# A change to a kernel

A Trainium2 kernel in Tile. Each change is traced through the code before it is run; then its result is given, and at the end why.

## The inputs

From the reference program:

~~~python
D_MODEL = 1024
BATCH = 1
SEQ = 256
DEPTH = 1
CONV_W = D_MODEL
CONV_K = 3
M_HEADS = 8
M_V = D_MODEL
M_DV = M_V // M_HEADS
M_DK = M_DV // 2
M_QK = M_HEADS * M_DK
QK_CONV_K = 4
CHUNK = 64
P_HEADS = 8
N_KEYS = 128
N_EXPERTS = N_KEYS * N_KEYS
P_TOPK = 16
P_DQ = 256
P_DKH = P_DQ // 2
P_BLOCK = 128
EPS = 1e-6
_IN_SIZES = (CONV_W, CONV_W, CONV_W, M_QK, M_QK, M_V, M_V, M_HEADS, M_HEADS, D_MODEL, D_MODEL)
IN_WIDTH = sum(_IN_SIZES)
SPLIT_IDX = tuple(int(s) for s in np.cumsum(_IN_SIZES)[:-1])
HEAD_DIM = 64
N_ATTN_HEADS = 8
ATTN_WIDTH = N_ATTN_HEADS * HEAD_DIM
LRU_WIDTH = D_MODEL - ATTN_WIDTH
N_LRU_BLOCKS = 8
LRU_BLOCK = LRU_WIDTH // N_LRU_BLOCKS
MIX_WIDTH = ATTN_WIDTH + LRU_WIDTH
IN_WIDTH_2 = 3 * ATTN_WIDTH + 2 * LRU_WIDTH
CONV_WIDTH = 4
LRU_C = 8.0
D_FF = 4 * D_MODEL
BLOCK_Q = 128
_drawn_inputs = setup_inputs
def setup_inputs(seed=0):
    out = dict(first_inputs(seed))
    for name, value in second_inputs(seed + 1).items():
        if name != "x":
            out[name + "_2"] = value
    return out
def setup_inputs(seed=0):
    import zlib
    import numpy as np
    out = dict(_drawn_inputs(seed))
    spreads = {}
    factors = {'norm1_pre': 2.814,
     'norm1_post': 3.609,
     'b_igate': 64.0,
     'mh_norm_w': 6.229,
     'norm2_post': 8.0,
     'norm1_g_2': 4.39,
     'conv_b_2': 6.39,
     'b_rg_2': 37.788,
     'b_ig_2': 31.492,
     'q_norm_g_2': 8.0,
     'k_norm_g_2': 8.0,
     'norm2_g_2': 9.342}
    for name, (base, spread) in spreads.items():
        noise = np.random.default_rng([zlib.crc32(name.encode()), seed]).standard_normal(out[name].shape)
        drawn = base * np.exp(spread * noise) if base else spread * noise
        out[name] = __import__('jax').numpy.asarray(drawn.astype(out[name].dtype))
    for name, factor in factors.items():
        out[name] = (out[name] * factor).astype(out[name].dtype)
    return out
~~~

## The kernel

This version passes the check below. Parts that the changes do not touch are left out, as marked.

~~~python
from contextlib import ExitStack
import numpy as np
import concourse.bass as bass
import concourse.tile as tile
from concourse import mybir
from concourse._compat import with_exitstack
F32 = mybir.dt.float32
F32R = mybir.dt.float32r
F16 = mybir.dt.float16
I32 = mybir.dt.int32
U32 = mybir.dt.uint32
AF = mybir.ActivationFunctionType
ALU = mybir.AluOpType
AX = mybir.AxisListType
PSUM = bass.MemoryType.PSUM
D, S, H, NE, TK = 1024, 256, 8, 128, 16
EPS = 1e-6
# ... lines 18 to 26 stand in the diff
F1 = 10
F3 = 2
LB = ('', ())
KO = 3
F2 = 10
KA = 0
KB = 2
NZ, NR, NW, ZR, NX, NY = (7, 1.7, 1.5, 50, 1.05, 1.05)
GROUPS = [(0, 1), (1, 2), (2, 4), (4, 8)]
RUNS = [(a, 16 // (lo + 1)) for lo, hi in GROUPS for a in range(lo, hi)]
NC50 = sum(n for _, n in RUNS) + 8
COLS = {}
_at = 0
for _n, _w in [("n1pre", 8), ("n1post", 8), ("n2pre", 8), ("n2post", 8), ("bada", 48), ("wca", 24), ("wcqk", 32),
               ("mhw", 8), ("n12", 8), ("n22", 8), ("wc2", 16), ("bc2", 4), ("brg", 4), ("big", 4), ("lam", 4),
               ("qg", 1), ("kg", 1), ("bif", 1), ("c", 8)]:
    COLS[_n] = (_at, _w)
    _at += _w
NCOL = _at
CST = {}
NCST = {}
for _t, _l in {"a": [("ident", 128), ("e2", 142), ("sel2", 16)], "b": [("mneg", 128), ("eh", 47), ("dup", 40), ("sel", 8)],
               "c": [("mneg2", 128), ("tri", 128)]}.items():
    _at = 0
    for _n, _w in _l:
        CST[_n] = (_t, _at, _w)
        _at += _w
    NCST[_t] = _at
def constants():
# ... lines 56 to 60 left out
    at("ident")[:] = np.eye(128)
# ... lines 62 to 73 left out
    i16 = np.repeat(np.arange(128), TB)[None, :].repeat(128, 0).astype(np.float16)
    start, size = np.zeros(16), np.zeros(16)
    start[1:8] = np.cumsum([n for _, n in RUNS])[:7]
    start[8:] = sum(n for _, n in RUNS) + np.arange(8)
    size[1:] = np.diff(start)
    pick = np.stack([start, size, np.arange(16)]).repeat(4, 1)[None].repeat(128, 0).astype(np.float16)
    return c, np.ascontiguousarray(i16), pick.reshape(128, 3 * 64)
class Banks:
# ... lines 82 to 84 left out
    def __getitem__(self, at):
        _, j, s = at
        return self.t[j // 2][:, j % 2, s]
@with_exitstack
def body(ctx: ExitStack, tc: tile.TileContext, a: dict):
    nc = tc.nc
    V, A, G, T, SY = nc.vector, nc.scalar, nc.gpsimd, nc.tensor, nc.sync
# ... lines 92 to 103 left out
    col = cp.tile([128, NCOL], F32, name="col")
    epsc = cp.tile([128, 1], F32, name="epsc")
    ones = cp.tile([128, 128], F32, name="ones")
    def C(n, i=None, w=128):
        t, o, ww = CST[n]
        return cst[t][:, o:o + ww] if i is None else cst[t][:, o + i * w:o + i * w + w]
    def K(n, j=0):
        o, _ = COLS[n]
        return col[:, o + j:o + j + 1]
    def KS(n):
        o, w = COLS[n]
        return col[:, o:o + w]
    def load(src):
        raw = sp.tile([128, 2048], F32, tag="raw", name="raw", bufs=3)
        d = SY.dma_start(out=raw, in_=src)
        if len(first) < 3:
            first.append(tc.keep_in_program_order(d))
        return raw
    first = []
    sps = [sp] * 3
    def split(raw, on=V, by=A):
        sps.append(sps.pop(0))
        n = sps.count(sps[0])
        wh = sps[0].tile([128, 1024], F32R, tag="wh", name="wh", bufs=n)
        wl = sps[0].tile([128, 1024], F32R, tag="wl", name="wl", bufs=n)
        by.copy(wh, raw) if by is A else by.tensor_copy(wh, raw)
        last = on.tensor_sub(wl, raw, wh)
        if on is V:
            low_part[:] = [last]
        return wh, wl
    low_part = []
    def chunks(src, blocks, ready=(), late={}, pool_=()):
        at = 0
        for b in blocks:
            raw = ready[b] if b < len(ready) else load(src[b])
            for i in range(2):
                half_ = raw[:, i * 1024:(i + 1) * 1024]
                by, ins = late.get(at, (A, None))
                with tc.issue_after(ins.ins) if ins else ExitStack():
                    made = split(half_, G if at in pool_ else V, by)
                at += 1
                yield made
    def mm3(ps, w, x, start=False, stop=False, skip=False):
        (wh, wl), (xh, xl) = w, x
        n = xl.shape[-1]
        T.matmul(ps, lhsT=wh, rhs=xh, start=start, stop=False, skip_group_check=skip)
        T.matmul(ps[:, :n], lhsT=wh, rhs=xl, start=False, stop=False, skip_group_check=skip)
        return T.matmul(ps, lhsT=wl, rhs=xh, start=False, stop=stop, skip_group_check=skip)
# ... lines 152 to 156 left out
    def wide(ws, out, ps_tile, xh, xl, scale=None):
        ps = [ps_tile() for _ in range(2)]
        for i in range(2):
            wh, wl = next(ws)
# ... lines 161 to 167 left out
        for t in range(2):
            if scale is None:
                o = out(t)
                A.copy(o, ps[t].rearrange("p (a n) -> p a n", n=o.shape[-1]))
            else:
                A.activation(out(t), ps[t], AF.Copy, scale=scale[:, t:t + 1])
    def gemms(pss, ws, xh, xl, n=256, at={}, outer=0):
        for k in range(8):
            for ps, (wh, wl) in zip(pss, ws):
# ... lines 177 to 180 left out
        def low(ps, wl, k):
            return T.matmul(ps, lhsT=wl[:, k * 128:(k + 1) * 128], rhs=xh[:, k, :n], start=False, stop=k == 7)
        for k in range(outer):
# ... lines 184 to 186 left out
            with tc.issue_after(last.ins) if k in at else ExitStack():
                for ps, (_, wl) in zip(pss, ws):
                    last = low(ps, wl, k)
        with tc.issue_after(last.ins):
            for ps, (_, wl) in zip(pss, ws):
                for k in range(outer, 8):
                    last = low(ps, wl, k)
# ... lines 194 to 200 left out
    def acc_tok(acc, *steps, first=False, last=False, then=lambda t, c: None):
        for t in range(2):
            ts_ = slice(t * 128, (t + 1) * 128)
            for c in range(2):
                cs = slice(c * 512, (c + 1) * 512)
                for n, ((wh, wl), (xh, xl)) in enumerate(steps):
                    T.matmul(acc[t][c], lhsT=xh[:, ts_], rhs=wh[:, cs], start=first and n == 0, stop=False)
                    T.matmul(acc[t][c], lhsT=xl[:, ts_], rhs=wh[:, cs], start=False, stop=False)
                    T.matmul(acc[t][c], lhsT=xh[:, ts_], rhs=wl[:, cs], start=False, stop=last and n == len(steps) - 1)
                then(t, c)
    def split_act(hi, lo, src, scale=None):
        if scale is None:
            A.copy(hi, src)
            V.tensor_sub(lo, src, hi)
        else:
            A.activation(hi, src, AF.Copy, scale=scale)
            V.scalar_tensor_tensor(out=lo, in0=src, scalar=scale, in1=hi.bitcast(F32), op0=ALU.mult, op1=ALU.subtract)
    def rsqrt(pool_, ss, scale, eps, n=128):
        s = sp.tile([128, 256], F32, tag="rs", name="rs", bufs=1)
        r = pool_.tile([128, 256], F32, tag="rr", name="rr", bufs=1)
        A.activation(s[:n], ss, AF.Sqrt, bias=eps, scale=scale)
        V.reciprocal(r[:n], s[:n])
        return r
    def table(name):
        tc.keep_in_program_order(A.preload_act_table_set(name))
    def presum(pool_, src, n=8, on=V):
        total = sp.tile([128, 256], F32, tag="rs", name="total", bufs=1)
        A.activation(total, src[:, 0, :], AF.Square)
        for j in range(1, n):
            sq = pool_.tile([128, 256], F32, tag="sq", name="sq", bufs=4)
            A.activation(sq, src[:, j, :], AF.Square)
# ... lines 232 to 234 left out
    def squares(pool_, ps, src, total, n=8):
        T.matmul(ps, lhsT=ones, rhs=total, start=True, stop=n == 8)
        for j in range(n, 8):
            sq = pool_.tile([128, 256], F32, tag="sq", name="sq", bufs=4)
            last = A.activation(sq, src[:, j, :], AF.Square)
            T.matmul(ps, lhsT=ones, rhs=sq, start=False, stop=j == 7)
        return last if n < 8 else None
    def sums(pool_, ps, src, total, n=8):
        last = None
        for j in range(n - 1 if n else 0, 8):
            sq = total
            if j >= n:
                sq = pool_.tile([128, 256], F32, tag="sq", name="sq", bufs=4)
                last = A.activation(sq, src[:, j, :], AF.Square)
            for t in range(2):
                mm = T.matmul(ps[:, 256 + t:257 + t], lhsT=sq[:, t * 128:(t + 1) * 128], rhs=ones[:, 0:1],
                              start=j == max(n - 1, 0) and t == 0, stop=j == 7, skip_group_check=True)
        return last, mm
    def fill(ps, n, after=None):
        with tc.issue_after(after.ins) if after else ExitStack():
            for _ in range(n):
                T.matmul(ps[:, :128], lhsT=ones, rhs=ones, start=True, stop=True)
    def norm(pool_, ps, spare=None, after=None, n=(0, 0)):
        c = pool_.tile([128, 4], F32, tag="rc", name="rc", bufs=1)
        root = A.activation(c[:, 0:2], ps[:, 256:258], AF.Sqrt, bias=epsc, scale=1.0 / D)
# ... lines 260 to 262 left out
        for t in range(2):
            mm = T.matmul(ps[:, t * 128:(t + 1) * 128], lhsT=c[:, 2 + t:3 + t].to_broadcast([128, 128]), rhs=C("ident"),
                          start=t == 0, stop=t == 1, skip_group_check=True)
# ... lines 266 to 268 left out
        return r, mm, root, inv, A.copy(r, ps[:, :256])
    def scaled(src, gain, hh, hl, j):
        A.activation(hh[:, j, :256], src[:, j, :], AF.Copy, scale=gain[:, j:j + 1])
        V.scalar_tensor_tensor(out=hl[:, j, :256], in0=src[:, j, :], scalar=gain[:, j:j + 1],
                               in1=hh[:, j, :256].bitcast(F32), op0=ALU.mult, op1=ALU.subtract)
    def biased(u, bias, hh, hl, j):
        A.activation(hh[:, j, :256], u, AF.Identity, bias=bias[:, j:j + 1])
        return V.scalar_tensor_tensor(out=hl[:, j, :256], in0=u, scalar=bias[:, j:j + 1], in1=hh[:, j, :256].bitcast(F32),
                               op0=ALU.add, op1=ALU.subtract)
    def modulated(pool_, src, r, gain, bias, hh, hl):
        for j in range(8):
            u = pool_.tile([128, 256], F32, tag="u", name="u", bufs=2)
            V.scalar_tensor_tensor(out=u, in0=src[:, j, :], scalar=gain[:, j:j + 1], in1=r, op0=ALU.mult, op1=ALU.mult)
            last = biased(u, bias, hh, hl, j)
        return last
    def norm_tokens(acc, yt, rt):
        def ended(t, c):
# ... lines 286 to 289 left out
            A.activation(rt[:, t, 3:4], rt[:, t, 2:3], AF.Sqrt, bias=epsc, scale=1.0 / D)
            V.reciprocal(rt[:, t, 4:5], rt[:, t, 3:4])
            A.activation(yt[:, t, 0:512], acc[t][0], AF.Copy, scale=rt[:, t, 4:5])
            V.tensor_scalar(out=yt[:, t, 512:1024], in0=acc[t][1], scalar1=rt[:, t, 4:5], scalar2=None, op0=ALU.mult)
        return ended
    def turn_and_add(yt, turned, gain, then, n):
        for t in range(2):
            ts_ = slice(t * 128, (t + 1) * 128)
            for j in range(8):
                T.transpose(turned[t][j // 4][:, j % 4 * 128:j % 4 * 128 + 128], yt[:, t, j * 128:(j + 1) * 128],
                            C("ident"))
            if t == 0:
                fill(mmt(), n)
            for j in range(8):
                V.scalar_tensor_tensor(out=x[:, j, ts_], in0=turned[t][j // 4][:, j % 4 * 128:j % 4 * 128 + 128],
                                       scalar=gain[:, j:j + 1], in1=x[:, j, ts_], op0=ALU.mult, op1=ALU.add)
# ... lines 306 to 308 left out
    def advance(gens, n=1):
        due[0] += n
        for _ in range(int(due[0])):
# ... lines 312 to 336 left out
    ada = cp.tile([128, 48], F32, name="ada")
    prm = cp.tile([128, 32], F32, name="prm")
    lru = cp.tile([128, 17], F32, name="lru")
    def lru_constants(pool_):
        lam = KS("lam")
        sv = pool_.tile([128, 8, 4], F32, name="sv")
        V.scalar_tensor_tensor(out=sv[:, 0, :], in0=lam, scalar=-1.0, in1=lam, op0=ALU.mult, op1=ALU.min)
# ... lines 344 to 355 left out
        V.tensor_scalar(out=sv[:, 7, :], in0=lam, scalar1=-1.0, scalar2=0.0, op0=ALU.mult, op1=ALU.max)
        V.scalar_tensor_tensor(out=sv[:, 7, :], in0=sv[:, 6, :], scalar=2.0, in1=sv[:, 7, :], op0=ALU.mult, op1=ALU.add)
        V.tensor_scalar_mul(lru[:, 0:4], sv[:, 7, :], 2.0)
        V.tensor_scalar_mul(lru[:, 13:17], sv[:, 7, :], -4.0)
        V.tensor_scalar_mul(lru[:, 4:8], KS("brg"), 0.5)
        V.tensor_scalar_mul(lru[:, 8:12], KS("big"), 0.5)
        V.tensor_mul(lru[:, 12:13], K("qg"), K("kg"))
        V.tensor_scalar_mul(lru[:, 12:13], lru[:, 12:13], 0.125)
    with ExitStack() as p1:
        f8 = pool("f8", stack=p1)
        m1 = pool("m1", stack=p1)
        sps.append(pool("sp1", stack=p1))
        crow = m1.tile([128, 1024], F32, name="crow")
        cc = m1.tile([128, 8], F32, name="ccol")
        tc.keep_in_program_order(SY.dma_start(out=cc, in_=a["c"]))
        A.dma_start(out=col, in_=a["cols"])
        A.dma_start(out=cst["a"], in_=a["ca"])
        def slot_of(name, slot, dt=F32):
            return f8.tile([128, 2080], dt, tag=f"s{slot}", name=name)
        def big(name, slot, dt=F32):
            return slot_of(name, slot, dt)[:, :2048].rearrange("p (j n) -> p j n", j=8)
        def product(raw, j):
            scr = m1.tile([128, 1024], F32, tag="adas", name="scr", bufs=1)
            return V.scalar_tensor_tensor(out=scr, in0=raw, scalar=0.5, in1=crow, op0=ALU.mult, op1=ALU.mult,
                                          accum_out=ada[:, j:j + 1])
        def adapt():
            for b in range(16):
                raw = m1.tile([128, 2048], F32, tag="araw", name="araw", bufs=2)
                SY.dma_start(out=raw, in_=a["wada"][8 + b])
                for i in range(2):
                    tc.keep_in_program_order(product(raw[:, i * 1024:(i + 1) * 1024], 16 + 2 * b + i))
                    yield
        bo, _ = COLS["bada"]
        def gains(at, w, out, one):
            V.tensor_add(out, ada[:, at:at + 8], col[:, bo + at:bo + at + 8])
            return V.scalar_tensor_tensor(out=out, in0=out, scalar=one, in1=w, op0=ALU.add, op1=ALU.mult)
        hh, hl = halves()
        pm = ExitStack()
        psl = pool("psl", PSUM, pm)
        def bank(tag, n=512):
            return psl.tile([128, 512], F32, tag=tag, name=tag, bufs=1)[:, :n]
# ... lines 397 to 405 stand in the diff
        A1, B1, one, half, cs, ct = (m1.tile([128, 8], F32, name=n) for n in ("A1", "B1", "one", "half", "cs", "ct"))
        rc = m1.tile([128, 4], F32, tag="rc", name="rc", bufs=1)
# ... lines 408 to 426 stand in the diff
        def load_c(e, _):
            A.activation(ct, cc, AF.Tanh, scale=0.5)
            V.scalar_tensor_tensor(out=cs, in0=ct, scalar=1.0, in1=cc, op0=ALU.add, op1=ALU.mult)
            V.tensor_scalar_add(one, col[:, bo + 8:bo + 16], 1.0)
            V.tensor_mul(one, one, KS("n1pre"))
# ... lines 432 to 451 stand in the diff
                A.activation(sq, x[:, j, :], AF.Square)
                plan(e + 1, sums_of, sq, j)
        def sums_of(sq, j):
            for t in range(2):
                T.matmul(aux[:, 256 + t:257 + t], lhsT=sq[:, t * 128:(t + 1) * 128], rhs=ones[:, 0:1],
                         start=j == 0 and t == 0, stop=j == 7, skip_group_check=True)
        def norm_of():
            A.activation(rc[:, 0:2], aux[:, 256:258], AF.Sqrt, bias=epsc, scale=1.0 / D)
            V.reciprocal(rc[:, 2:4], rc[:, 0:2])
            for t in range(2):
                T.matmul(aux[:, t * 128:(t + 1) * 128], lhsT=rc[:, 2 + t:3 + t].to_broadcast([128, 128]), rhs=C("ident"),
                         start=False, stop=t == 1, skip_group_check=True)
            A.copy(r1, aux[:, :256])
        def load_w(e, n):
            if n == 6:
                raws[3] = sp.tile([128, 2048], F32, tag="raw", name="raw", bufs=3)
            p = halfload(raws[n // 2], a["wqk"][n // 2], n % 2)
            if n < 4:
                sps.append(sps.pop(0))
                nb = sps.count(sps[0])
                wh, wl = (sps[0].tile([128, 1024], F32R, tag=t, name=t, bufs=nb) for t in ("wh", "wl"))
            else:
                t = f8.tile([128, 2080], F32R, tag=f"s{n - 2 if n < 7 else 9}", name="w4")
                wh, wl = t[:, :1024], t[:, 1024:2048]
            A.copy(wh, p)
            ws.append((wh, wl))
            plan(e + 1, lambda: V.tensor_sub(wl, p, wh.bitcast(F32)))
            if n < 7:
# ... lines 480 to 501 stand in the diff
        def normed_of(k):
# ... lines 503 to 513 stand in the diff
            A.activation(hh[:, k, :256], u[:, k, :], AF.Identity, bias=B1[:, k:k + 1])
            plan(len(ORD.split()) + 2, low_of, k)
        def low_of(k):
            V.scalar_tensor_tensor(out=hl[:, k, :256], in0=u[:, k, :], scalar=B1[:, k:k + 1],
                                   in1=hh[:, k, :256].bitcast(F32), op0=ALU.add, op1=ALU.subtract)
        ready_w, ready_s, ready_b = [], [], []
        def first_products(n, k):
            if n is None:
                ready_s.append(k)
                pairs = [(i, k) for i in ready_w]
            else:
                ready_w.append(n)
                pairs = [(n, i) for i in ready_s]
            for n, k in pairs:
                T.matmul(pss[n][:, :256], lhsT=ws[n][0][:, k * 128:(k + 1) * 128], rhs=xh[:, k, :256], start=k == 0,
                         stop=False, skip_group_check=True)
        def last_products(n, k):
            if n is None:
                ready_b.append(k)
                pairs = [(i, k) for i in low]
            else:
                low.append(n)
                pairs = [(n, i) for i in ready_b]
            for n, k in pairs:
                for w_, x_ in ((0, xl), (1, xh)):
# ... lines 539 to 545 stand in the diff
            for f, args in agenda[e]:
                f(*args)
        qz = big("qz", 2)
        G.memset(qz, 0.0)
        bg = []
        bg_ada = [adapt()]
        def later_gains():
            gains(16, KS("n1post"), prm[:, 0:8], 0.0)
            gains(32, KS("n2pre"), prm[:, 8:16], 1.0)
            V.tensor_add(prm[:, 16:24], ada[:, 24:32], col[:, bo + 24:bo + 32])
            return gains(40, KS("n2post"), prm[:, 24:32], 0.0)
        kk = big("kk", 3)
        def conv(src, taps, w, out, j):
            A.activation(out, src[:, 0:256], AF.Copy, scale=w(0, j))
            for i in range(1, taps):
                V.scalar_tensor_tensor(out=out, in0=src[:, i:i + 256], scalar=w(i, j), in1=out, op0=ALU.mult,
                                       op1=ALU.add)
        def unit_qk(ps, j):
            pad = m1.tile([128, 259], F32, tag="pad", name="pad", bufs=2)
            V.memset(pad[:, 0:3], 0.0)
            if j < 7:
                V.tensor_reduce(out=B1[:, j:j + 1], in_=ps[:, 256:258], axis=AX.X, op=ALU.add)
                V.tensor_mul(pad[:, 3:259], ps[:, :256], r1)
                A.activation(pad[:, 3:259], pad[:, 3:259], AF.Identity, bias=B1[:, j:j + 1])
            else:
                A.copy(pad[:, 3:259], ps)
            y = m1.tile([128, 256], F32, tag="cv", name="cv", bufs=2)
            conv(pad, 4, lambda i, j: K("wcqk", 8 * i + j), y, j)
            t = m1.tile([128, 256], F32, tag="cvt", name="cvt", bufs=2)
            A.activation(t, y, AF.Tanh, scale=0.5)
            if j < 4:
                for i in range(2):
                    s_ = slice(64 * i, 64 * i + 64)
                    V.scalar_tensor_tensor(out=qz[s_, 2 * j + i, :], in0=t[s_], scalar=1.0, in1=y[s_], op0=ALU.add,
                                           op1=ALU.mult)
            else:
                V.scalar_tensor_tensor(out=kk[:, j - 4, :], in0=t, scalar=1.0, in1=y, op0=ALU.add, op1=ALU.mult)
        floor = m1.tile([40, 256], F32, name="floor")
        negm = m1.tile([40, 256], F32R, name="negm")
        selr = m1.tile([40, 8], F32R, name="selr")
        def spread_row(row, h):
            ps = bct()
            T.matmul(ps, lhsT=selr[:, h:h + 1].to_broadcast([40, 128]), rhs=row, start=True, stop=True)
            return ps
        def parts(out, src, at):
            n = out.shape[0]
            A.copy(out, src)
            V.tensor_sub(out[at:], src[at:n], out[at:].bitcast(F32))
        acol = m1.tile([128, 2, 2, 8], F32, name="acol")
        rw = m1.tile([128, 5, 256], F32, name="rw")
        def gates(wif):
            wifh, wifl = (m1.tile([128, 8, 72], F32R, name=n) for n in ("wifh", "wifl"))
            A.copy(selr, C("sel")[:40])
            split_act(wifh, wifl, wif)
            pif = bank("num", 256)
            for k in range(8):
                mm3(pif[:72], (wifh[:, k, :], wifl[:, k, :]), (hh[:, k, :256], hl[:, k, :256]), start=k == 0, stop=k == 7)
            V.tensor_scalar(out=rw[:72, 0, :], in0=pif[:72], scalar1=K("bif")[:72], scalar2=None, op0=ALU.add)
            f = rw[64:72]
            V.scalar_tensor_tensor(out=f[:, 1, :], in0=f[:, 0, :], scalar=-1.0, in1=f[:, 0, :], op0=ALU.mult, op1=ALU.min)
            A.activation(f[:, 2, :], f[:, 1, :], AF.Exp)
            A.activation(f[:, 3, :], f[:, 2, :], AF.Ln, bias=1.0)
# ... lines 608 to 610 left out
            T.matmul(pf[:40], lhsT=C("dup")[64:72], rhs=f[:, 4, :], start=True, stop=True)
            g = rw[:40]
            V.tensor_copy(g[:, 1, :], pf[:40])
            onesr = ones[:40, 0:1].to_broadcast([40, 256])
            V.tensor_tensor_scan(out=g[:, 2, :], data0=onesr, data1=g[:, 1, :], initial=0.0, op0=ALU.mult, op1=ALU.add)
            V.tensor_sub(g[:, 3, :], g[:, 0, :], g[:, 2, :])
            V.tensor_tensor_scan(out=g[:, 4, :], data0=onesr, data1=g[:, 3, :], initial=0.0, op0=ALU.mult, op1=ALU.max)
            V.tensor_add(g[:, 1, :], g[:, 2, :], g[:, 4, :])
            A.activation(floor, g[:, 1, :], AF.Exp, scale=-1.0)
# ... lines 620 to 622 left out
            for t in range(2):
                T.transpose(pt[:, 8 * t:8 * t + 8], g[:8, 3, t * 128:(t + 1) * 128], C("ident")[:8, :8])
                T.transpose(pt[:, 16 + 8 * t:24 + 8 * t], floor[:8, t * 128:(t + 1) * 128], C("ident")[:8, :8])
            V.tensor_copy(acol, pt[:, :32].rearrange("p (i t h) -> p i t h", i=2, t=2))
        v = slot_of("v", 4).rearrange("p (t h n) -> p t h n", t=2, h=8)
        V.memset(v[:, :, :, 128:130], 1.0)
        cv = chunks(a["wv"], range(4), pool_=PV)
        cst["b"] = m1.tile([128, NCST["b"]], F32, name="cb")
        for t in ORD2.split():
            n = int(t[1])
            if t[0] == "l":
                wif = m1.tile([128, 8, 72], F32, name="wif")
                tc.keep_in_program_order(SY.dma_start(out=wif, in_=a["wif"].rearrange("p (k n) -> p k n", k=8)))
                SY.dma_start(out=cst["b"], in_=a["cb"])
            elif t[0] == "q":
                pss.append(mmt())
                gemm(pss[-1], ws[7], hh, hl)
            elif t[0] == "u":
                unit_qk(pss[n], n)
# ... lines 642 to 645 left out
        num_, sto = big("num", 5).rearrange("p (t j) n -> p t (j n)", t=2), big("sto", 9)
        dv = m1.tile([128, 4, 8, 2], F32, name="dv")
        def head(h):
            sc = bank("sc", 384)
            kj = kk[:, h // 2, :]
            T.matmul(sc[:, 0:256], lhsT=kj[:, 0:128], rhs=qz[:, h, :], start=True, stop=True)
            T.matmul(sc[:, 256:384], lhsT=kj[:, 128:256], rhs=qz[:, h, 128:256], start=True, stop=True)
            nb = spread_row(negm, h)
            yield
            w = m1.tile([128, 384], F32, tag="mw", name="mw", bufs=2)
            V.scalar_tensor_tensor(out=w[:, 0:128], in0=nb[:, 0:128], scalar=acol[:, 0, 0, h:h + 1], in1=C("mneg"),
                                   op0=ALU.add, op1=ALU.add)
            V.scalar_tensor_tensor(out=w[:, 256:384], in0=nb[:, 128:256], scalar=acol[:, 0, 1, h:h + 1], in1=C("mneg"),
                                   op0=ALU.add, op1=ALU.add)
            V.tensor_scalar(out=w[:, 128:256], in0=nb[:, 128:256], scalar1=acol[:, 0, 0, h:h + 1], scalar2=None,
                            op0=ALU.add)
            A.activation(w, w, AF.Exp)
            yield
            V.scalar_tensor_tensor(out=w, in0=sc, scalar=0.03125, in1=w, op0=ALU.mult, op1=ALU.mult)
            yield
            num = bank("num").rearrange("p (t n) -> p t n", t=2)
            for t, i in ((0, 0), (1, 0), (1, 1)):
                T.matmul(num[:, t, :130], lhsT=w[:, (t + i) * 128:(t + i + 1) * 128], rhs=v[:, i, h, :],
                         start=t == 0, stop=(t, i) != (1, 0), skip_group_check=True)
            yield
            d = dv[:, :, h, :]
            A.activation(d[:, 0, :], num[:, :, 128], AF.Abs)
            V.tensor_max(d[:, 0, :], d[:, 0, :], acol[:, 1, :, h])
            V.scalar_tensor_tensor(out=d[:, 0, :], in0=d[:, 0, :], scalar=EPS * 128.0, in1=d[:, 0, :], op0=ALU.mult,
                                   op1=ALU.mult)
            sq = m1.tile([128, 256], F32, tag="sq", name="sq", bufs=4)
            for t in range(2):
                A.activation(sq[:, :128], num[:, t, :128], AF.Square, accum_out=d[:, 1, t:t + 1])
            A.copy(num_[:, :, h * 128:(h + 1) * 128], num[:, :, :128])
# ... lines 680 to 686 left out
        for j in range(8):
            pc = mmt()
            gemm(pc, next(cw), hh, hl)
            cc = m1.tile([128, 256], F32, tag="cc", name="cc", bufs=2)
            A.copy(cc, pc)
# ... lines 692 to 694 left out
            pad = m1.tile([128, 259], F32, tag="pad", name="pad", bufs=2)
            V.memset(pad[:, 0:2], 0.0)
            V.tensor_mul(pad[:, 2:258], px, cc)
            y = m1.tile([128, 256], F32, tag="cv", name="cv", bufs=2)
# ... lines 699 to 704 left out
            if j in ORD3:
                unit_qk(pss[ORD3[j]], ORD3[j])
            advance(bg, 2)
            advance(bg_ada, 2)
        for j, w in enumerate(chunks(a["wo"], range(4))):
            ps = mmt()
            gemm(ps, w, hh, hl)
            A.activation(sto[:, j, :], ps, AF.Tanh, scale=0.5)
# ... lines 713 to 717 left out
        A.activation(dv[:, 2], dv[:, 2], AF.Sqrt, scale=4.0 / 128.0)
        V.reciprocal(dv[:, 3], dv[:, 2])
        tga, tgm = big("tga", 2), big("tgm", 3)
        for j, w in enumerate(chunks(a["wga"], range(4))):
            ps = mmt()
            gemm(ps, w, hh, hl)
            A.activation(tga[:, j, :], ps, AF.Tanh, scale=0.5)
            advance(bg_ada)
        ymh, yml = big("ymh", 4, F32R), big("yml", 8, F32R)
        def normed():
            for h in range(8):
                ps = bct()
                for t in range(2):
                    n = num_[:, t, h * 128:(h + 1) * 128]
                    A.activation(n, n, AF.Copy, scale=dv[:, 3, h, t:t + 1])
                    T.transpose(ps[:, t * 128:(t + 1) * 128], n, C("ident"))
                u = m1.tile([128, 256], F32, tag="u", name="u", bufs=2)
                V.scalar_tensor_tensor(out=u, in0=sto[:, h, :], scalar=1.0, in1=ps, op0=ALU.add, op1=ALU.mult)
# ... lines 736 to 738 left out
        for j, w in enumerate(chunks(a["wgm"], range(4))):
            ps = mmt()
            gemm(ps, w, hh, hl)
            last = A.activation(tgm[:, j, :], ps, AF.Tanh, scale=0.5)
# ... lines 743 to 784 left out
    with ExitStack() as p2:
# ... lines 786 to 793 left out
        pss = [mmt(258), gt()[:, :258], gt()[:, :258], mmt(258)]
        ss2 = pacc.tile([128, 512], F32, tag="acc0", name="ss2")[:, :258]
        r2 = []
        gemms(pss, wq, hh, hl, 258, at={KA: lambda: sums(m2, ss2, x, total2, 6)[1],
                                              KB: lambda: (r2.append(norm(m2, ss2)), r2[0][1])[1]}, outer=KO)
        r2 = r2[0][0]
        made = modulated(m2, x, r2, prm[:, 8:16], prm[:, 16:24], hh, hl)
        h2h, h2l = hh, hl
        io16 = m2.tile([128, 128, TB], F16, name="io16")
        A.dma_start(out=io16, in_=a["io16"].rearrange("p (i t) -> p i t", t=TB))
# ... lines 804 to 810 left out
        def z_chunk(i, w, ps=None):
            s_ = i // 32
            if s_ not in zt:
                zt[s_] = zq[s_ % 3].tile([128, 32, 256], F32, tag=f"z{s_ % 3}", name="z")
# ... lines 815 to 821 left out
        def route(t, hq, st):
            sc = st
# ... lines 824 to 899 left out
        A.dma_start(out=pick, in_=a["pick"].rearrange("p (c a h) -> p c a h", c=3, a=16))
# ... lines 901 to 905 left out
        A.dma_start(out=sk, in_=a["sk"].rearrange("p (h n) -> p h n", h=16))
# ... lines 907 to 1057 left out
    with ExitStack() as p3:
# ... lines 1059 to 1069 left out
        A.dma_start(out=cst["c"], in_=a["cc"])
        selr = m3.tile([104, 16, 64], F32R, name="selr")
        wg = m3.tile([128, 2, 4, 128], F32, name="wg")
        A.dma_start(out=wg, in_=a["wg"].rearrange("p (g j n) -> p g j n", g=2, j=4))
# ... lines 1074 to 1083 left out
        pss, ws = [mmt(), mmt(), pz.tile([128, 512], F32, tag="o", name="mm3", bufs=1)[:, :256],
# ... lines 1085 to 1091 left out
        V.tensor_scalar(out=e2, in0=ssx[:104], scalar1=EPS / D, scalar2=EPS * EPS, op0=ALU.mult, op1=ALU.add)
# ... lines 1093 to 1114 left out
        def row_norms():
            for j in range(8):
                row_sums(j)
            V.scalar_tensor_tensor(out=rr, in0=rows, scalar=1.0 / 64, in1=e2, op0=ALU.mult, op1=ALU.add)
            A.activation(rr, rr, AF.Sqrt)
            V.reciprocal(rr, rr)
            A.copy(selr, C("sel2")[:104, :, None].to_broadcast([104, 16, 64]))
            A.copy(rp_, rr)
# ... lines 1123 to 1129 left out
        def gates_of(*js):
# ... lines 1131 to 1136 left out
            for pg, j in zip(pgs, js):
                for g_, dst in ((0, tr), (1, ti_)):
                    A.activation(dst[:, j, :], pg[:, g_, :], AF.Tanh, scale=0.5,
                                 bias=lru[:, 4 + 4 * g_ + j:5 + 4 * g_ + j])
                A.activation(av[:, j, :], tr[:, j, :], AF.Exp, scale=lru[:, 13 + j:14 + j], bias=lru[:, 13 + j:14 + j])
                last = A.activation(tr[:, j, :], tr[:, j, :], AF.Tanh, scale=lru[:, j:j + 1], bias=lru[:, j:j + 1])
                V.scalar_tensor_tensor(out=u2[:, j, :], in0=ti_[:, j, :], scalar=1.0, in1=u2[:, j, :], op0=ALU.add,
                                       op1=ALU.mult)
                V.scalar_tensor_tensor(out=u2[:, j, :], in0=av[:, j, :], scalar=1.0, in1=u2[:, j, :], op0=ALU.add,
                                       op1=ALU.mult)
# ... lines 1147 to 1149 left out
        for j in range(4):
# ... lines 1151 to 1158 left out
            A.activation(u2[:, j, :], pad[:, 0:256], AF.Identity, scale=K("wc2", j), bias=K("bc2", j))
            for i in range(1, 4):
                V.scalar_tensor_tensor(out=u2[:, j, :], in0=pad[:, i:i + 256], scalar=K("wc2", 4 * i + j),
                                       in1=u2[:, j, :], op0=ALU.mult, op1=ALU.add)
        gl = big("gl", F32, 4)
        for j in range(4):
            ps = mmt()
            gemm(ps, next(cx), hh, hl)
            if j == 1:
                last = gates_of(2, 3)
                with tc.issue_after(last.ins):
                    last = A.activation(tr, tr, AF.Sqrt, scale=0.25)
            V.tensor_mul(gl[:, j, :], ps, r3)
            rb = spread_head(j)
            for i in range(2):
                s_ = slice(64 * i, 64 * i + 64)
                V.scalar_tensor_tensor(out=q2[s_, 2 * j + i, :], in0=qk[s_, j, :], scalar=lru[s_, 12:13],
                                       in1=rb[s_], op0=ALU.mult, op1=ALU.mult)
# ... lines 1177 to 1185 left out
        def recurrence():
            for j in range(4):
                V.tensor_mul(u2[:, j, :], u2[:, j, :], tr[:, j, :])
                V.tensor_tensor_scan(out=u2[:, j, :], data0=av[:, j, :], data1=u2[:, j, :], initial=0.0, op0=ALU.mult,
                                     op1=ALU.add)
# ... lines 1191 to 1193 left out
        def scores():
            for h in range(8):
# ... lines 1196 to 1201 left out
                V.tensor_tensor(out=zs[:, 0:3:2, :], in0=zc3[:, 0:3:2, :],
                                in1=C("mneg2")[:, None, :].to_broadcast([128, 2, 128]), op=ALU.add)
                A.copy(zs[:, 1, :], zc3[:, 1, :])
                A.activation(e, zs, AF.Abs)
                with tc.issue_after(last.ins):
                    A.activation(e, e, AF.Exp, scale=-1.0)
                    A.activation(e, e, AF.Ln, bias=1.0)
                V.scalar_tensor_tensor(out=e, in0=zs, scalar=0.0, in1=e, op0=ALU.max, op1=ALU.add)
                yield
        def attention():
            for h0 in range(0, 8, 2):
                Rs = [mmt(384).rearrange("p (c t) -> p c t", c=3) for _ in range(2)]
                for h, R in zip((h0, h0 + 1), Rs):
                    e = e8[:, h]
                    T.matmul(R[:, 0:2, :], lhsT=C("tri"), rhs=e[:, 0:2, :], start=True, stop=False)
                    T.matmul(R[:, 1, :], lhsT=ones, rhs=e[:, 2, :], start=False, stop=True)
                    T.matmul(R[:, 2, :], lhsT=C("tri"), rhs=e[:, 2, :], start=True, stop=True)
                for h, R in zip((h0, h0 + 1), Rs):
                    V.tensor_sub(zs8[:, h], zs8[:, h], R)
# ... lines 1221 to 1250 left out
        for j in range(8):
            V.tensor_add(x[:, j, :], x[:, j, :], acc[:, j, :])
            scaled(x, KS("n22"), hh, hl, j)
        acc = [[pacc.tile([128, 512], F32, tag=f"acc{2 * t + c}", name="acc") for c in range(2)] for t in range(2)]
        xt = zs8.rearrange("p h c t -> p (h c t)")[:, :2048].rearrange("p (t n) -> p t n", t=2)
        def turn(i):
            t, q = divmod(i, 4)
            pt = pz.tile([128, 512], F32, tag=("o", "zr")[i % 2], name="pt", bufs=1)
            for k in range(2):
                T.transpose(pt[:, k * 128:(k + 1) * 128], x[:, 2 * q + k, t * 128:(t + 1) * 128], C("ident"))
            A.copy(xt[:, t, q * 256:(q + 1) * 256], pt[:, :256])
        cu, cd = chunks(a["wup"], range(16)), chunks(a["wdn"], range(16))
        pss, ws = [mmt(), mmt(), pz.tile([128, 512], F32, tag="o", name="mm3", bufs=1)[:, :256],
                   pz.tile([128, 512], F32, tag="zr", name="mm4", bufs=1)[:, :256]], [next(cu) for _ in range(4)]
        fill(pss[3], F3)
        gemms(pss, ws, hh, hl)
        mid = []
        for n in range(32):
            if n < 4:
                ps = pss[n]
# ... lines 1271 to 1276 left out
            mid.append((m3.tile([128, 256], F32R, tag="mh", name="mh", bufs=3),
# ... lines 1278 to 1284 left out
            if n == 8:
# ... lines 1286 to 1288 left out
                V.tensor_scalar(out=r4, in0=ssx[:, 256:258], scalar1=1.0 / D, scalar2=EPS, op0=ALU.mult, op1=ALU.add)
# ... lines 1290 to 1292 left out
        def finish(t, c):
            for h in range(2):
                at = slice(c * 512 + h * 256, c * 512 + h * 256 + 256)
                V.scalar_tensor_tensor(out=xt[:, t, at], in0=acc[t][c][:, h * 256:h * 256 + 256], scalar=r4[:, t:t + 1],
                                       in1=xt[:, t, at], op0=ALU.mult, op1=ALU.add)
                if h or (t, c) == (1, 1):
                    at = slice(at.start if (t, c) == (1, 1) else c * 512, at.stop)
                    SY.dma_start(out=a["out"].rearrange("p (t n) -> p t n", t=2)[:, t, at], in_=xt[:, t, at])
        acc_tok(acc, *[(next(cd), mid[k]) for k in (30, 31)], last=True, then=finish)
def layout(x, c, w_ada, b_ada, norm1_pre, norm1_post, w_in, conv_a_w, conv_qk_w, b_igate, b_fgate, mh_norm_w,
           w_branch_a, w_branch_m, w_out, norm2_pre, norm2_post, peer_wq, peer_subkeys, peer_u, peer_v, norm1_g_2,
           w_in_2, conv_w_2, conv_b_2, w_rg_2, b_rg_2, w_ig_2, b_ig_2, lru_lambda_2, q_norm_g_2, k_norm_g_2, w_out_2,
           norm2_g_2, w_up_2, w_down_2):
    n = lambda v: np.asarray(v)
    ca = np.ascontiguousarray
    def feat(v):
        v = n(v).reshape(-1, 128)
        return v.T
    def colchunks(w, starts):
        w3 = w.reshape(8, 128, -1)
        blk = [np.stack([w3[:, :, s:s + 128] for s in starts[i:i + 2]], 0) for i in range(0, len(starts), 2)]
        return ca(np.stack(blk, 0).transpose(0, 3, 1, 2, 4)).reshape(len(blk), 128, 2048)
    def wide(w, c0, nb):
        w3 = w.reshape(8, 128, -1)[:, :, c0:c0 + 256 * nb].reshape(8, 128, nb, 256)
        return ca(w3.transpose(2, 1, 0, 3)).reshape(nb, 128, 2048)
    def rows(w):
        nb = w.shape[0] // 256
        return ca(w.reshape(nb, 2, 128, 1024).transpose(0, 2, 1, 3)).reshape(nb, 128, 2048)
    r = {}
# ... lines 1322 to 1329 stand in the diff
        cols[:, o:o + w] = v
    put("c", feat(c))
    put("n1pre", feat(norm1_pre)), put("n1post", feat(norm1_post))
    put("n2pre", feat(norm2_pre)), put("n2post", feat(norm2_post))
    put("bada", feat(b_ada)), put("wca", feat(conv_a_w)), put("wcqk", feat(conv_qk_w)), put("mhw", feat(mh_norm_w))
    put("n12", feat(norm1_g_2)), put("n22", feat(norm2_g_2)), put("wc2", feat(conv_w_2)), put("bc2", feat(conv_b_2))
    put("brg", feat(b_rg_2)), put("big", feat(b_ig_2)), put("lam", feat(lru_lambda_2))
    put("qg", np.concatenate([n(q_norm_g_2)[0]] * 2)[:, None]), put("kg", np.concatenate([n(k_norm_g_2)[0]] * 2)[:, None])
    o = COLS["bif"][0]
    cols[0:8, o], cols[32:40, o], cols[64:72, o] = n(b_igate)[0], n(b_igate)[0], n(b_fgate)[0]
    r["cols"] = cols
    w = n(w_in)[0]
    c128 = lambda s, k: [s + 128 * i for i in range(k)]
    r["wqk"] = colchunks(w, c128(3072, 8))
    r["wv"] = wide(w, 4096, 4)
    r["wcxb"] = colchunks(w, [s + 128 * j for j in range(8) for s in (0, 2048, 1024)])
    r["wo"] = colchunks(w, c128(5120, 8))
    wif = np.zeros((128, 8, 72), np.float32)
    w3 = w.reshape(8, 128, -1).transpose(1, 0, 2)
    wif[:, :, 0:8] = wif[:, :, 32:40] = w3[:, :, 6144:6152]
    wif[:, :, 64:72] = w3[:, :, 6152:6160]
    r["wif"] = wif.reshape(128, 576)
    r["wga"] = colchunks(w, c128(6160, 8))
    r["wgm"] = colchunks(w, c128(7184, 8))
    r["wba"] = colchunks(n(w_branch_a)[0], c128(0, 8))
    r["wbm"] = colchunks(n(w_branch_m)[0], c128(0, 8))
    r["wout"] = rows(n(w_out)[0])
    r["wq"] = colchunks(n(peer_wq)[0], c128(0, 16))
    r["sk"] = ca(n(peer_subkeys)[0].reshape(16, 128, 128).transpose(2, 0, 1)).reshape(128, 2048)
    u = n(peer_u)[0].reshape(128, 64, 2, 8, 128)
    r["uT"] = ca(u.transpose(1, 4, 2, 3, 0)).reshape(64, 128, 2048)
    r["ev"] = ca(n(peer_v)[0].reshape(128, 64, 2048).transpose(1, 0, 2))
    w = n(w_in_2)[0]
    r["wqk2"] = colchunks(w, c128(0, 8))
    r["wv2"] = wide(w, 1024, 2)
    r["wxg"] = colchunks(w, c128(1536, 8))
# ... lines 1366 to 1371 left out
    r["wg"] = wg.reshape(128, 1024)
    order = [4, 5, 6, 7, 0, 1, 2, 3]
    r["wout2"] = rows(n(w_out_2)[0].reshape(8, 128, 1024)[order].reshape(1024, 1024))
    r["wup"] = colchunks(n(w_up_2)[0], c128(0, 32))
# ... lines 1376 to 1379 left out
def kernel(**inputs):
# ... lines 1381 to 1394 left out
    o = r.results[0]["out_0_dram"].reshape(128, 2, 1024)
    return np.ascontiguousarray(o.transpose(1, 0, 2)).reshape(1, 256, 1024)
~~~

## The check

Each version is built for the chip and then run in the instruction-level simulator with its race detector on. The run must end, and the outputs must be finite and agree with the reference within bounds. A version can fail by a data race, a semaphore race, a deadlock, NaN or inf, wrong values, a read of memory that it has not written, or a refusal by the build. The simulator fills memory that was never written with NaN and refuses most reads of bytes that still belong to an earlier tile. Tile gives a tile its slot at its first write; tiles of one tag take their slots in the order in which the code first writes them, while other ready work may be reordered; a deadlock over slots is found when the kernel is built.

## Change 1, to the kernel above

~~~diff
--- before.py
+++ after.py
@@ -18,9 +18,9 @@
 NEG = -1e30
 GS = 2.0 ** 14
 TB = 8
-ORD = "C S0 X0 S1 X1 W0 S2 S3 W1 S4 W2 S5 W3 S6 S7 B0 W4 B1 W5 B2 W6 B3 B4 B5 B6 B7 W7"
+ORD = "C S0 X0 R S1 X1 S2 W0 S3 S4 W1 S5 S6 W2 S7 W3 B0 B1 W4 B2 W5 B3 W6 B4 B5 B6 B7 W7"
 ORD2 = "u0 u1 q7 v0 u4 v1 l0 u7 u2 v2 g0 v3"
-NS = 5
+BY_PE = "S0 S2 S4 S6 B0 B1".split()
 ORD3 = {0: 5, 2: 6, 4: 3}
 F0 = 6
 PV = ()
@@ -397,9 +397,8 @@
         def bct():
             return bank("bc", 256)
         pss = [pmm.tile([128, 512], F32, tag="mm", name="mm", bufs=2)[:, :258] for _ in range(2)]
-        rows2 = [bank(t) for t in ("den", "ssq")]
         scl = bank("psb")
-        pss += [bank("sc", 258), rows2[0][:, :258], bank("num", 258), rows2[1][:, :258], scl[:, :258]]
+        pss += [bank(t, 258) for t in ("sc", "den", "num", "ssq")] + [scl[:, :258]]
         aux = bank("bc")
         xh, xl = (slot_of(n, i, F32R)[:, :2064].rearrange("p (j n) -> p j n", j=8) for n, i in (("xh", 6), ("xl", 7)))
         u = big("u", 5)
@@ -408,19 +407,37 @@
         r1 = m1.tile([128, 256], F32, name="r1")
         raws = [sp.tile([128, 2048], F32, tag="raw", name="raw", bufs=3) for _ in range(3)]
         raws.append(None)
-        stage, ws, done, low = {}, [], [], []
+        stage, ws, low = [], [], []
         def halfload(raw, src, i):
             h_ = slice(i * 1024, (i + 1) * 1024)
             tc.keep_in_program_order(SY.dma_start(out=raw[:, h_], in_=src[:, h_]))
             return raw[:, h_]
-        def adaload(src, t, n):
-            b = (t, n // 2)
-            if n % 2 == 0:
-                if b in (("S", 0), ("S", 3), ("B", 2)):
-                    stage[b] = slot_of("araw", 8)[:, :2048]
-                else:
-                    stage[b] = m1.tile([128, 2048], F32, tag="araw", name="araw", bufs=2)
-            return halfload(stage[b], src[n // 2], n % 2)
+        def adaload(t, n):
+            if len(stage) % 2 == 0:
+                made = slot_of("araw", 8)[:, :2048] if len(stage) in (0, 6, 12) else \
+                    m1.tile([128, 2048], F32, tag="araw", name="araw", bufs=2)
+            else:
+                made = stage[-1]
+            stage.append(made)
+            if f"{t}{n}" in BY_PE:
+                i, src = BY_PE.index(f"{t}{n}"), a["wsc"]
+            else:
+                i, src = n, a["wada"][4:] if t == "S" else a["wada"]
+            raw = made[:, len(stage) % 2 * 1024:len(stage) % 2 * 1024 + 1024]
+            tc.keep_in_program_order(SY.dma_start(out=raw, in_=src[i // 2, :, i % 2 * 1024:i % 2 * 1024 + 1024]))
+            return raw
+        def ada_block(t, k):
+            raw = adaload(t, k)
+            if f"{t}{k}" not in BY_PE:
+                j = k + (8 if t == "S" else 0)
+                tc.keep_in_program_order(product(raw, j))
+                return ada[:, j:j + 1], 1.0
+            i = BY_PE.index(f"{t}{k}")
+            ps = scl[:, 128 * (i % 4):128 * (i % 4) + 128]
+            for i in range(8):
+                T.matmul(ps, lhsT=raw[:, i * 128:(i + 1) * 128], rhs=cs[:, i:i + 1].to_broadcast([128, 128]),
+                         start=i == 0, stop=i == 7, skip_group_check=True)
+            return ps[:, 0:1], 0.5
         agenda = {}
         def plan(at, f, *args):
             agenda.setdefault(at, []).append((f, args))
@@ -432,20 +449,18 @@
             V.tensor_scalar_mul(half, KS("n1pre"), 0.5)
             for n in range(F0):
                 T.matmul(scl[:, :128], lhsT=ones, rhs=ones, start=True, stop=True)
-            plan(6, row_of_c)
-        def row_of_c():
-            for i in range(2):
-                for k in range(4):
-                    T.matmul(rows2[i][:, k * 128:(k + 1) * 128], lhsT=cs[:, 4 * i + k:4 * i + k + 1].to_broadcast([128, 128]),
-                             rhs=C("ident"), start=k == 0, stop=k == 3, skip_group_check=True)
-                A.copy(crow[:, i * 512:(i + 1) * 512], rows2[i])
+        def load_row(e, _):
+            tc.keep_in_program_order(SY.dma_start(out=crow, in_=a["crow"]))
+            scr = m1.tile([128, 1024], F32, tag="adas", name="tc", bufs=1)
+            A.activation(scr, crow, AF.Tanh, scale=0.5)
+            V.scalar_tensor_tensor(out=crow, in0=scr, scalar=1.0, in1=crow, op0=ALU.add, op1=ALU.mult)
         def load_x(e, n):
             js = slice(4 * n, 4 * n + 4)
             tc.keep_in_program_order(SY.dma_start(out=x[:, js, :], in_=a["xT"].rearrange("p (j t) -> p j t", j=8)[:, js, :]))
             for i in range(2):
-                plan(e + 3 + i, squares_of, e + 3 + i, 4 * n + 2 * i)
+                plan(9 + 4 * n + 2 * i, squares_of, 9 + 4 * n + 2 * i, 4 * n + 2 * i)
             if n:
-                plan(e + 7, norm_of)
+                plan(17, norm_of)
         def squares_of(e, j0):
             for j in range(j0, j0 + 2):
                 sq = m1.tile([128, 256], F32, tag="sq", name="sq", bufs=4)
@@ -480,22 +495,11 @@
                 plan(e + 1, first_products, n, None)
                 plan(e + 2, last_products, n, None)
         def load_scale(e, k):
-            if k >= NS:
-                tc.keep_in_program_order(product(adaload(a["wada"][4:], "S", k), 8 + k))
-                plan(e + 1, gain_of, k)
-                plan(e + 2, first_products, None, k)
-                plan(max(e + 3, 13), normed_of, k)
-                return
-            raw = adaload(a["wsc"], "S", k)
-            for i in range(8):
-                T.matmul(scl[:, 128 * (k % 4):128 * (k % 4) + 128], lhsT=raw[:, i * 128:(i + 1) * 128],
-                         rhs=cs[:, i:i + 1].to_broadcast([128, 128]), start=i == 0, stop=i == 7, skip_group_check=True)
-            plan(e + 1, gain_of, k)
-            plan(max(e + 3, 13), normed_of, k)
+            plan(e + 1, gain_of, k, *ada_block("S", k))
+            plan(max(e + 3, 18), normed_of, k)
             plan(e + 2, first_products, None, k)
-        def gain_of(k):
-            by_pe = scl[:, 128 * (k % 4):128 * (k % 4) + 1], half
-            s_, w_ = by_pe if k < NS else (ada[:, 8 + k:9 + k], KS("n1pre"))
+        def gain_of(k, s_, factor):
+            w_ = half if factor == 0.5 else KS("n1pre")
             V.scalar_tensor_tensor(out=A1[:, k:k + 1], in0=s_, scalar=w_[:, k:k + 1], in1=one[:, k:k + 1], op0=ALU.mult,
                                    op1=ALU.add)
             scaled(x, A1, xh, xl, k)
@@ -503,11 +507,10 @@
             V.scalar_tensor_tensor(out=u[:, k, :], in0=x[:, k, :], scalar=A1[:, k:k + 1], in1=r1, op0=ALU.mult,
                                    op1=ALU.mult)
         def load_shift(e, k):
-            product(adaload(a["wada"], "B", k), k)
-            plan(e + 1, shift_of, k)
+            plan(e + 1, shift_of, k, *ada_block("B", k))
             plan(e + 2, last_products, None, k)
-        def shift_of(k):
-            V.tensor_add(B1[:, k:k + 1], ada[:, k:k + 1], col[:, bo + k:bo + k + 1])
+        def shift_of(k, s_, factor):
+            A.activation(B1[:, k:k + 1], s_, AF.Identity, scale=factor, bias=col[:, bo + k:bo + k + 1])
             A.copy(xh[:, k, 256:257], B1[:, k:k + 1])
             V.tensor_sub(xh[:, k, 257:258], B1[:, k:k + 1], xh[:, k, 256:257].bitcast(F32))
             A.copy(xl[:, k, 256:258], xh[:, k, 256:258])
@@ -539,7 +542,7 @@
                     T.matmul(pss[n], lhsT=ws[n][w_][:, k * 128:(k + 1) * 128], rhs=x_[:, k, :], start=False,
                              stop=k == 7 and w_ == 1, skip_group_check=True)
         for e, t in enumerate(ORD.split()):
-            {"X": load_x, "C": load_c, "W": load_w, "S": load_scale, "B": load_shift}[t[0]](e, int(t[1:] or 0))
+            {"X": load_x, "C": load_c, "R": load_row, "W": load_w, "S": load_scale, "B": load_shift}[t[0]](e, int(t[1:] or 0))
             for f, args in agenda.pop(e, ()):
                 f(*args)
         for e in sorted(agenda):
@@ -1322,8 +1325,8 @@
     r["xT"] = ca(n(x)[0].reshape(256, 8, 128).transpose(2, 1, 0)).reshape(128, 2048)
     w = n(w_ada)[0]
     r["wada"] = ca(w.reshape(1024, 24, 2, 128).transpose(1, 3, 2, 0)).reshape(24, 128, 2048)
-    r["c"] = feat(c)
-    r["wsc"] = colchunks(w, [1024 + 128 * i for i in range(6)])
+    r["c"], r["crow"] = feat(c), n(c).reshape(1, 1024).repeat(128, 0)
+    r["wsc"] = colchunks(w, [1024 * (t[0] == "S") + 128 * int(t[1:]) for t in BY_PE])
     cols = np.zeros((128, NCOL), np.float32)
     def put(name, v):
         o, w = COLS[name]
~~~

### Trace

1. The diff, hunk by hunk.
- Constants: `ORD` gains an `R` entry and is reordered; `NS` goes; `BY_PE` lists six blocks.
- PSUM: `rows2` goes; `pss` still takes banks sc, den, num, ssq, plus `scl` (psb).
- `adaload` is rewritten (tags s8 and araw, halves chosen by `len(stage)`). `ada_block` is new: PE into `scl` columns, or `product` into `ada`.
- `row_of_c` is replaced by `load_row`: a DMA into `crow`, with scratch from tag adas.
- `load_x`: `squares_of` at entries 9, 11, 13, 15 and `norm_of` at 17.
- `load_scale`, `gain_of`: `normed_of` at `max(e + 3, 18)`.
- `load_shift`, `shift_of`: B1 now comes from an ACTIVATE.
- The dispatch gains `R`; the host gains `crow` and a new `wsc`.

2. Entry numbers of the new `ORD`: C 0, S0 1, X0 2, R 3, S1 4, X1 5, S2 6, W0 7, S3 8, S4 9, W1 10, S5 11, S6 12, W2 13, S7 14, W3 15, B0 16, B1 17, W4 18, B2 19, W5 20, B3 21, W6 22, B4 to B7 23 to 26, W7 27. Each entry runs its handler and then `agenda.pop(e, ())`.

3. Do the PSUM banks still fit? There are two mm buffers, then psb, sc, den, num, ssq and bc, which makes 8 banks. The removed `rows2` were the den and ssq tiles themselves. This closes.

4. Do the `adaload` halves collide? The append precedes `len(stage) % 2`, so the first block takes half 1 (columns 1024 to 2047) and the second takes half 0. The third opens a new araw tile and again takes half 1. The last, the sixteenth, has length 16 and takes half 0. Every pair covers both halves once. New tiles open at lengths 0, 6 and 12 in s8 and at 2, 4, 8, 10 and 14 in araw, the same places as the old S0, S3 and B2 blocks. Block (S6, S7) in s8 waits for the readers of S0 (matmuls) and S1 (`product`), both of which precede it in code. No cycle appears.

5. Is `crow` ready for the first `product`? That is S1 at entry 4. `load_row` at 3 writes all of [128, 1024], then forms (tanh(c/2) + 1)·c with scratch tag adas. `product` takes the same tag later, so first writes keep code order. The host's `crow` is c repeated over 128 rows in natural order, which matches the last axis of `wada`. With scalar 0.5 the value is silu(c)·w. How the host dictionary reaches `a` lies in left-out lines.

6. Are the PE blocks right? `BY_PE.index` gives S0 0, S2 1, S4 2, S6 3, B0 4, B1 5. The host stacks `wsc` in that order, with starts 1024 + 128n for S and 128n for B, and `src[i // 2, :, i % 2 * 1024 ...]` picks the matching half. `ps` is sliced before the inner loop reuses `i`. Columns are 0, 128, 256, 384, then 0 and 128 again; B0 overwrites S0's columns only after `gain_of(0)` at entry 2 has read them. A `start` clears bits over the bank but not data, as the Trainium skill's PSUM page says, so finished groups survive. PE values are doubled; `half` and factor 0.5 undo that.

7. Does `pss[6]`, which shares the psb bank, meet a pending block? W6 is entry 22, so `first_products` for it comes at 23. The last PE result, B1's, is read by `shift_of(1)` at 18, and both are overlapping regions of one tile, so the order is tracked.

8. Are the square sums complete at `norm_of`? `squares_of` at 15 covers j = 6 and 7, and its `sums_of` runs at 16. `norm_of` runs at 17 and writes `r1`. So `r1` first exists after agenda 17, which explains `max(e + 3, 18)`: S0 gives max(4, 18) = 18, S4 gives max(12, 18) = 18, S7 gives max(17, 18) = 18. Every `normed_of(k)` therefore runs in agenda 18.

9. Who reads what `normed_of` writes? It writes `u[:, k, :]`. The hunk at old lines 503 to 513 ends with `A.copy(xl[:, k, 256:258], xh[:, k, 256:258])`, in `shift_of`; the very next kernel line, still in that body, is `A.activation(hh[:, k, :256], u[:, k, :], AF.Identity, bias=B1[:, k:k + 1])`. So `shift_of(k)` reads `u[:, k, :]`. It is planned by `plan(e + 1, shift_of, k, ...)`.

10. Is `u[:, k, :]` written before that read, for each k?
- k = 0: B0 is entry 16, so `shift_of(0)` runs in agenda 17, while `normed_of(0)` runs in agenda 18. The read comes first in code.
- k = 1: B1 is entry 17, so `shift_of(1)` is appended to agenda 18 at entry 17. The eight `normed_of` calls were appended to that list at entries 1 to 14, so they run first.
- k = 7: B7 is entry 26, agenda 27, well after.
In the previous code B0 sat at entry 15 and ran its shift at 16, while `normed_of(0)` was at max(4, 13) = 13. The moved threshold 18 has overtaken the first shift.

11. Could another write cover the bytes? `u = big("u", 5)` is created from f8 tag s5 with no memset in the printed lines, and its only printed writer is the `V.scalar_tensor_tensor(out=u[:, k, :], ...)` of `normed_of`. At agenda 17 not one column of `u` has been written, so the tile has not even received a slot by a first write. The later write of `u[:, 0, :]` is a new writer behind the read, a write-after-read edge; dependency tracking follows code order and cannot turn it into a producer. `low_of(0)` at the end sees the written `u`, but the high part `hh[:, 0, :256]` was already taken.

12. Remaining places. `shift_of` with an immediate scale and a [128, 1] F32 bias, from PSUM or SBUF, is an operand form ScalarE takes. `first_products` and `last_products` follow their operands by at least one entry.

13. Weighing: the slots, values and PSUM bookkeeping hold, and the one fault is the ACTIVATE on `u[:, 0, :]` one entry ahead of its only writer. It is certain on every schedule, since the order is fixed in code. The read itself is of memory nobody has written; NaN in `hh` would be only its consequence. The forecast is a failure by a read of unwritten memory.

Verdict before the run: it reads memory that it has not written, or goes out of bounds (chance of passing: 4 in 100).

### Result

The version read memory that it had not written, or went out of bounds.

~~~text
RuntimeError: Attempt to read data for sbuf tensor u_106 (id: 20) accessed memory that's uninitialized
~~~

## Trying a fix

Step 10 already found this fault. `u_106` matches tile `u`, whose column 0 `shift_of(0)` reads in agenda 17, one entry before `normed_of(0)` writes it in agenda 18. The message names no line and leaves `id: 20` unexplained; the tie rests on the printed order.

~~~diff
--- before.py
+++ after.py
@@ -508,5 +508,5 @@
                                    op1=ALU.mult)
         def load_shift(e, k):
-            plan(e + 1, shift_of, k, *ada_block("B", k))
+            plan(max(e + 1, 18), shift_of, k, *ada_block("B", k))
             plan(e + 2, last_products, None, k)
         def shift_of(k, s_, factor):
~~~

Agenda 18 now holds eight `normed_of` calls, then `shift_of(0)`, `last_products(None, 0)` and `shift_of(1)`, so every read of `u` follows its write. B0's PSUM columns stay untouched until `pss[6]` starts at agenda 23. Lowering 18 to 17 would put `normed_of(0)` and `normed_of(1)` ahead of `norm_of`. No tile is added. The remaining risk is a second fault, such as values or the left-out input mapping. Chance of passing: 87 in 100.

The patched version passed the check.

The run confirms that agenda 18, behind `normed_of(0)`, is late enough for `shift_of(0)`, and that no second failure follows; the patched version was not run on a chip. The patch cures the fault. It moves one call: block 0's column of `B1`, its columns 256 and 257 of `xh` and `xl`, and `hh[:, 0, :256]` are written one agenda later, the first three still ahead of `last_products(None, 0)` in the same agenda. The other seven shifts keep their entries.

## Why change 1 failed

Dependency tracking follows code order and cannot make a later write the producer of an earlier read. Here code order comes from the agenda, where two separate rules place the two ends: an offset for the shift and a floor for `normed_of`.

The passing kernel kept the same read, protected by numbers: its `B0` was entry 15, its shift ran at 16, and its floor for `normed_of` was 13.

By the code, a chip would be harmed: `hh[:, 0, :256]` would be built from stale bytes. `low_of` subtracts that same high part from the true sum, so finite garbage is partly offset; the size of the error was not run.

The trace in hindsight. The forecast was right. Step 10 decided it, with step 9 for the read and step 11 for the missing writer; recounted, these hold, as do the entries 0 to 27, the squares at 9, 11, 13 and 15 and the last sums at 16. The result settles that nothing else fills `u` before the read; step 11 could speak only of printed writers. Step 5 left the host's passing of `crow` to left-out lines, and the patched version, which keeps `load_row`, answers that by passing.

To carry over. When a hand-written schedule is renumbered or the floor of a producer is moved, recompute for every block the place of each reader of that producer's output, including its place within a shared agenda entry and a read that sits inside a function planned by another entry's offset.
